# A change to a kernel

A Trainium2 kernel in Tile. Each change is traced through the code before it is run; then its result is given, and at the end why.

## The inputs

From the reference program:

~~~python
D_MODEL = 1024
BATCH = 1
SEQ = 1024
DEPTH = 1
DEC_BATCH = 1
DEC_SEQ = 64
PAST_LEN = 128
CHUNK = 64
PLE_DIM = 256
N_HEADS = 8
QK_NOPE = 64
QK_ROPE = 32
QK_DIM = QK_NOPE + QK_ROPE
V_DIM = 64
Q_LORA = 256
KV_LORA = 256
ROPE_THETA = 10000.0
ATTN_SCALE = QK_DIM ** -0.5
CONV_DIM = 512
CONV_W = 3
N_GROUPS = 4
EXPERTS_PER_GROUP = 8
N_EXPERTS = N_GROUPS * EXPERTS_PER_GROUP
TOP_K = 2
EXPERT_HIDDEN = 256
MOE_BLOCK = 128
Q_BLOCK = 128
EPS = 1e-6
IN_COLS = Q_LORA + KV_LORA + QK_ROPE + 3 * CONV_DIM + 2 * D_MODEL
kernel_name = "mla_shortconv_gated_hier_moe_stream_step"
_drawn_inputs = setup_inputs
def setup_inputs(seed: int = 0) -> dict:
    key = jax.random.key(seed)
    ks = jax.random.split(key, 32)
    L = DEPTH
    return {
        "x_prompt": _normal(ks[0], (BATCH, SEQ, D_MODEL), 1.0),
        "x_sample": _normal(ks[1], (DEC_BATCH, DEC_SEQ, D_MODEL), 1.0),
        "cache_kv_latent": _normal(ks[2], (L, DEC_BATCH, PAST_LEN, KV_LORA), 1.0),
        "cache_k_rope": _normal(ks[3], (L, DEC_BATCH, PAST_LEN, QK_ROPE), 1.0),
        "state_conv": _normal(ks[4], (L, DEC_BATCH, CONV_W - 1, CONV_DIM), 1.0),
        "p_prompt": _normal(ks[5], (L, BATCH, SEQ, PLE_DIM), 1.0),
        "p_sample": _normal(ks[6], (L, DEC_BATCH, DEC_SEQ, PLE_DIM), 1.0),
        "g_mix": _gain(ks[7], (L, D_MODEL)),
        "w_in": _normal(ks[8], (L, D_MODEL, IN_COLS), D_MODEL ** -0.5),
        "g_cq": _gain(ks[9], (L, Q_LORA)),
        "w_uq": _normal(ks[10], (L, Q_LORA, N_HEADS * QK_DIM), Q_LORA ** -0.5),
        "g_qn": _gain(ks[11], (L, QK_NOPE)),
        "g_qr": _gain(ks[12], (L, QK_ROPE)),
        "g_ckv": _gain(ks[13], (L, KV_LORA)),
        "w_ukv": _normal(ks[14], (L, KV_LORA, N_HEADS * (QK_NOPE + V_DIM)), KV_LORA ** -0.5),
        "g_kn": _gain(ks[15], (L, QK_NOPE)),
        "g_kr": _gain(ks[16], (L, QK_ROPE)),
        "w_oa": _normal(ks[17], (L, N_HEADS * V_DIM, D_MODEL), (N_HEADS * V_DIM) ** -0.5),
        "conv_w": _normal(ks[18], (L, CONV_W, CONV_DIM), CONV_W ** -0.5),
        "w_oc": _normal(ks[19], (L, CONV_DIM, D_MODEL), CONV_DIM ** -0.5),
        "w_o": _normal(ks[20], (L, D_MODEL, D_MODEL), D_MODEL ** -0.5),
        "g_ffn": _gain(ks[21], (L, D_MODEL)),
        "w_rg": _normal(ks[22], (L, D_MODEL, N_GROUPS), D_MODEL ** -0.5),
        "b_rg": _normal(ks[23], (L, N_GROUPS), 0.01),
        "w_re": _normal(ks[24], (L, D_MODEL, N_EXPERTS), D_MODEL ** -0.5),
        "b_re": _normal(ks[25], (L, N_EXPERTS), 0.01),
        "w1": _normal(ks[26], (L, N_EXPERTS, D_MODEL, EXPERT_HIDDEN), D_MODEL ** -0.5),
        "w3": _normal(ks[27], (L, N_EXPERTS, D_MODEL, EXPERT_HIDDEN), D_MODEL ** -0.5),
        "w2": _normal(ks[28], (L, N_EXPERTS, EXPERT_HIDDEN, D_MODEL), EXPERT_HIDDEN ** -0.5),
        "g_ple": _gain(ks[29], (L, D_MODEL)),
        "w_pg": _normal(ks[30], (L, D_MODEL, D_MODEL), D_MODEL ** -0.5),
        "w_ple": _normal(ks[31], (L, PLE_DIM, D_MODEL), PLE_DIM ** -0.5),
    }
def setup_inputs(seed=0):
    import zlib
    import numpy as np
    out = dict(_drawn_inputs(seed))
    spreads = {}
    factors = {'g_cq': 5.894,
     'g_qn': 7.779,
     'g_qr': 18.011,
     'g_kn': 5.203,
     'b_rg': 13.626,
     'g_ple': 7.122,
     'b_re': 3.454}
    for name, (base, spread) in spreads.items():
        noise = np.random.default_rng([zlib.crc32(name.encode()), seed]).standard_normal(out[name].shape)
        drawn = base * np.exp(spread * noise) if base else spread * noise
        out[name] = __import__('jax').numpy.asarray(drawn.astype(out[name].dtype))
    for name, factor in factors.items():
        out[name] = (out[name] * factor).astype(out[name].dtype)
    return out
~~~

## The kernel

This version passes the check below. Parts that the changes do not touch are left out, as marked.

~~~python
from contextlib import ExitStack
import concourse.bass as bass
import concourse.tile as tile
from concourse import mybir
from concourse._compat import with_exitstack
F32 = mybir.dt.float32
F32R = mybir.dt.float32r
BF16 = mybir.dt.bfloat16
I32 = mybir.dt.int32
AF = mybir.ActivationFunctionType
OP = mybir.AluOpType
AX = mybir.AxisListType
PSUM = bass.MemoryType.PSUM
T = 1088
NP = 1024
NS = 64
NT = 9
D = 1024
KD = 8
NH = 8
NK = 1216
NKP = 1280
EPS = 1e-6
SCALE = 96 ** -0.5
TB = 384
# ... lines 26 to 31 stand in the diff
NOROW = 2200.0
A2 = 2 * T
@with_exitstack
def body(ctx, tc, a):
    nc = tc.nc
    def pool(name, bufs=1, side=None, space=None):
# ... lines 38 to 43 left out
    def opened(*args, **kw):
        st = ExitStack()
        return st, st.enter_context(pool(*args, **kw))
    def hi(dst, src):
        nc.scalar.copy(dst, src)
    def lo(dst, src, h, eng=None):
        (eng or nc.vector).tensor_tensor(out=dst, in0=src, in1=h.bitcast(F32), op=OP.subtract)
    def mm3(ps, sh, sl, mh, ml, first, last):
        r = nc.tensor.matmul(ps, sh, mh, start=first, stop=False)
# ... lines 53 to 58 stand in the diff
        return raw
    def split(p, raw, shape, tag, bufs, eng=None):
        h = p.tile(shape, F32R, name=tag + "h", tag=tag + "h", bufs=bufs)
        l = p.tile(shape, F32R, name=tag + "l", tag=tag + "l", bufs=bufs)
        hi(h, raw)
        lo(l, raw, h[:], eng)
# ... lines 65 to 75 stand in the diff
    nc.gpsimd.memset(mhalf, -0.5)
    dram = ctx.enter_context(tc.tile_pool(name="dram", bufs=1, space=bass.MemoryType.DRAM))
    gscr = dram.tile([2, 8, 128, T], F32, name="gscr")
    qnd = [dram.tile([4, 128, n, 192], F32, name=f"qnd{n}{j}") for j, n in enumerate((4, 4, 1))]
    knd = [dram.tile([4, 128, n, 128], F32, name=f"knd{n}{j}") for j, n in enumerate((4, 4, 2))]
    ycd = dram.tile([8, 128, T - TB], F32, name="ycd")
    wsd = dram.tile([16, 2, 128, KD * 128], F32, name="wsd")
    vd = dram.tile([NH, 128, 10, 128], F32, name="vd")
    x1d = dram.tile([T, D], F32, name="x1d")
    h2d = dram.tile([T, D], F32, name="h2d")
    Yd = dram.tile([A2, D], F32, name="Yd")
    psA, pb = opened("pb", bufs=8, space=PSUM)
    def bank():
        return pb.tile([128, 512], F32, name="bk", tag="bk")
    hbs, hbp = opened("hTB")
    hB = [hbp.tile([128, KD, T - TB], F32R, name=f"hTB{n}") for n in "hl"]
    hs, hp = opened("hTA")
    hA = [hp.tile([128, KD, TB], F32R, name=f"hTA{n}") for n in "hl"]
# ... lines 94 to 99 left out
    zTh = zp.tile([128, 4, T], F32R, name="zTh")
    zTl = zp.tile([128, 4, T], F32R, name="zTl")
# ... lines 102 to 104 left out
    def g_load(g):
        wraw[g] = load(wp, [128, KD, 128], a["wing"][g], "w", 2)
    def g_split(g):
        wsp[g] = split(wp, wraw.pop(g), [128, KD, 128], "w", 2)
    def g_mm(ps, o, n, w, src, k0, k1, nk):
        xh, xl = src(o, n)
        r = [mm3(ps[:, :n], w[0][:, k], w[1][:, k], xh[:, k], xl[:, k], k == 0, k == nk - 1) for k in range(k0, k1)]
        return r[0]
    UW = T + 4
# ... lines 114 to 120 left out
    def ev_c(ct):
        csb = cp.tile([128, T], F32, name="csb", bufs=1)
# ... lines 123 to 161 left out
    xt_, hx_, rs_ = {}, {}, {}
    def A0(i):
        xt_[i] = load(xp, [128, D], a["x"][ROW0[i]:ROW0[i] + 128], "xt", 3)
    def A1(i):
        junk = xp.tile([128, D], F32, name="junk")
        ss = xp.tile([128, 1], F32, name="ss", bufs=3)
        nc.scalar.activation(junk, xt_[i], AF.Square, accum_out=ss)
        rs_[i] = xp.tile([128, 1], F32, name="rs", bufs=3)
# ... lines 170 to 188 left out
    def C(i):
        l0 = LO[i]
        c0 = ROW0[i] + l0
        n = 128 - l0
        for b in range(2):
            v = hb_[i][b].rearrange("p (j n) -> p j n", j=4)[:, :, l0:]
            xh, xl = hT(c0, n)
            hh = xh[:, 4 * b:4 * b + 4]
# ... lines 197 to 368 left out
    def L_stat(i):
        p1, p2 = st3[i]
        ss = lp.tile([128, 3], F32, name="ss3", bufs=2)
# ... lines 372 to 376 left out
        rs = lp.tile([128, 3], F32, name="rs3", bufs=2)
        rstd_c(rs, ss, cnorm[:, 16:19], 3)
        st3[i] += [rs, cq, ltk]
    def L_norm(i):
        p1, p2, rs, cq, ltk = st3[i]
        l0 = LO[i]
# ... lines 383 to 397 left out
        ps, ps2 = bank(), bank()
# ... lines 399 to 403 left out
    def L_ev(i):
        ps, ps2 = st3.pop(i)
        l0 = LO[i]
# ... lines 407 to 424 left out
    def q_a(i):
        xh, xl = cqT.pop(i)
        qn = hwp.tile([128, NH, 96], F32, name="qn")
        ss = hwp.tile([128, 16], F32, name="ssq")
# ... lines 429 to 436 left out
        rs = hwp.tile([128, 16], F32, name="rsq")
        rstd_c(rs, ss, cnorm[:, 0:16], 16)
        st4["q", i] = (ps2, rs, qn)
    def q_b(i):
        ps2, rs, qn = st4.pop(("q", i))
# ... lines 442 to 455 left out
    def kv_a(i):
# ... lines 457 to 465 left out
        ss = hwp.tile([128, 8], F32, name="ssk")
        nc.vector.tensor_reduce(out=ss, in_=kn, axis=AX.X, op=OP.add)
        rs = hwp.tile([128, 8], F32, name="rsk")
# ... lines 469 to 477 left out
    def kv_b(i):
        p, rs, kn = st4.pop(("k", i))
# ... lines 480 to 489 left out
    def fg_mm(j, c, k0):
# ... lines 491 to 496 left out
        first = g_mm(fps[j], o, n, fw[j], hT, k0, k0 + 2, KD)
        if pace:
            tc.add_manual_dep(first.ins, pace[-1].name,
# ... lines 500 to 598 left out
        ps = pT.tile([128, 512], F32, name="tp")
# ... lines 600 to 609 left out
        ps = pT.tile([128, 512], F32, name="tp")
# ... lines 611 to 620 left out
    UN = []
# ... lines 622 to 630 left out
    def u_S(u):
        h, i = UN[u]
        par = h % 2
        c0, nk, r0, _ = geo(i)
        nch = 1 if nk <= 512 else 2
        w = nk // nch
        ps = pS.tile([128, 2, 512], F32, name="S")
# ... lines 638 to 708 left out
    def u_out(h, po, c0, n):
# ... lines 710 to 714 left out
        nc.vector.tensor_tensor(out=aT[j][g, c0:c0 + n], in0=tmp[g, :n], in1=po[g, :n], op=OP.add)
# ... lines 716 to 723 left out
    for u in range(-3, NU + 1):
        if 0 <= u < NU:
            u_T(u)
        if u + 3 < NU:
            h3, i3 = UN[u + 3]
            first = u == -3 or UN[u + 2][0] != h3
            if first:
                while todo:
                    todo.pop(0)()
            u_S(u + 3)
            u_max(u + 3)
            if first and h3 + 1 < NH:
# ... lines 736 to 742 left out
        if todo and u >= 0:
            todo.pop(0)()
# ... lines 745 to 758 left out
    tab = ptab.tile([128, 64], F32, name="tab")
    fxs, fx = opened("flex")
    NHL, NY = 6, 3
# ... lines 762 to 768 stand in the diff
    wdma = []
    def w_dma(dst, src, eng=nc.sync):
        r = eng.dma_start(dst, src)
# ... lines 772 to 775 left out
        wdma.append(r.ins)
    def e_load(e, half=None, eng=nc.sync):
        for s in (0, 1) if half is None else (half,):
            t = slot(EP[e % len(EP)][s], [128, 3072], F32, "eraw")
            for j in range(3):
                w_dma(t[:, 1024 * j:1024 * j + 1024], a["we"][e, :, 3072 * s + 1024 * j:3072 * s + 1024 * j + 1024], eng)
            eraw[e, s] = t
    ys, yp = opened("ya", bufs=2)
    aTh, aTl = [], []
    for j in range(4):
        aTh.append(yp.tile([128, T], F32R, name=f"aTh{j}", bufs=1))
        aTl.append(yp.tile([128, T], F32R, name=f"aTl{j}", bufs=1))
    st6 = {}
    def y_load(d):
        st6["r", d] = load(yp, [128, 4, 128], a["woa"][:, d], "woa", 2)
        for s in range(2):
            st6["g", d, s] = load(yp, [128, T], gscr[s, d], "gm", 4)
    def y_split(d):
        st6["w", d] = split(yp, st6.pop(("r", d)), [128, 4, 128], "woa", 2)
    def y_ev(d, c, ps, o, n):
        mc, ga = st6["g", d, 0], st6["g", d, 1]
        g = ga[:, o:o + n]
# ... lines 798 to 804 stand in the diff
        for j in range(4):
            hi(aTh[j][:, o:o + n], aT[j][:, o:o + n])
            lo(aTl[j][:, o:o + n], aT[j][:, o:o + n], aTh[j][:, o:o + n])
    ats.close()
    lgp = ctx.enter_context(pool("lgp", side="right"))
    lg = lgp.tile([128, NT, 36], F32, name="lg")
    brt = lgp.tile([128, 36], F32, name="brt")
    gates = lgp.tile([128, 2, NT], F32, name="gates")
# ... lines 813 to 820 left out
    gplc = lgp.tile([128, KD], F32, name="gplc")
    M = lgp.tile([128, 2, NT, 32], BF16, name="M")
    rnk = lgp.tile([128, 2, NT], F32, name="rnk")
    slr = lgp.tile([128, 2, NT], F32, name="slr")
    mcf = lgp.tile([128, 32], BF16, name="mcf")
# ... lines 826 to 843 stand in the diff
        w = st6.pop(("w", d))
        for ci, (o, n) in enumerate(MCH):
            ps = bank()
            for k in range(4):
                mm3(ps[:, :n], w[0][:, k], w[1][:, k], aTh[k][:, o:o + n], aTl[k][:, o:o + n], k == 0, k == 3)
# ... lines 849 to 857 left out
            if ci == 2 and d == 4:
                nc.sync.dma_start(brt, a["gsm"][:, 576:612].to_broadcast([128, 36]))
# ... lines 860 to 865 left out
    fx2.append(fx2s.enter_context(pool("flex2")))
    xs2, xp2 = opened("xw")
    wbs, wbp = opened("woB")
# ... lines 869 to 875 stand in the diff
    wr = xp2.tile([128, KD, 36], F32, name="wrt")
    gcf = xp2.tile([128, KD], F32, name="gcf")
    nc.sync.dma_start(gffn, a["gbig"][1:2, :].to_broadcast([128, D]))
# ... lines 879 to 937 stand in the diff
        return x[:, :, None].to_broadcast([128, 4, 8])
    ed = edesc[:, None, :].to_broadcast([128, 4, 8])
    def route1(i):
        gl = lg[:, i, 0:4]
        el = lg[:, i, 4:36].rearrange("p (g e) -> p g e", g=4)
        d1, d2, oh1, oh2, es2 = (small(n, 4, 8, bufs=1) for n in ("d1", "d2", "oh1", "oh2", "es2"))
        wg, wm = small("wg", 4), small("wm", 1)
        wm1, wm2 = small("wm1", 4), small("wm2", 4)
        V_.tensor_reduce(out=m1[:, i], in_=el, axis=AX.X, op=OP.max)
        V_.tensor_reduce(out=gm[:, i:i + 1], in_=gl, axis=AX.X, op=OP.max)
        V_.tensor_tensor(out=d1, in0=el, in1=g4(m1[:, i]), op=OP.is_ge)
        V_.scalar_tensor_tensor(out=wg, in0=gl, scalar=gm[:, i:i + 1], in1=gdesc, op0=OP.is_ge, op1=OP.mult)
        V_.tensor_tensor(out=d1, in0=d1, in1=ed, op=OP.mult)
        V_.tensor_reduce(out=wm, in_=wg, axis=AX.X, op=OP.max)
        V_.tensor_reduce(out=wm1, in_=d1, axis=AX.X, op=OP.max)
        V_.tensor_scalar(out=goh[:, i], in0=gdesc, scalar1=wm, scalar2=val[:, i:i + 1], op0=OP.is_equal, op1=OP.mult)
        V_.tensor_tensor(out=oh1, in0=ed, in1=g4(wm1), op=OP.is_equal)
        V_.scalar_tensor_tensor(out=es2, in0=oh1, scalar=-1e30, in1=el, op0=OP.mult, op1=OP.add)
        V_.tensor_tensor(out=M[:, 0, i].rearrange("p (g e) -> p g e", g=4), in0=oh1, in1=g4(goh[:, i]), op=OP.mult)
        V_.tensor_reduce(out=m2[:, i], in_=es2, axis=AX.X, op=OP.max)
        V_.tensor_tensor(out=d2, in0=es2, in1=g4(m2[:, i]), op=OP.is_ge)
        V_.tensor_tensor(out=d2, in0=d2, in1=ed, op=OP.mult)
        V_.tensor_reduce(out=wm2, in_=d2, axis=AX.X, op=OP.max)
        V_.tensor_tensor(out=oh2, in0=ed, in1=g4(wm2), op=OP.is_equal)
        V_.tensor_tensor(out=M[:, 1, i].rearrange("p (g e) -> p g e", g=4), in0=oh2, in1=g4(goh[:, i]), op=OP.mult)
# ... lines 963 to 969 stand in the diff
        prk[i] = br
# ... lines 971 to 982 stand in the diff
        V_.tensor_reduce(out=rnk[:, :, i], in_=pr, axis=AX.X, op=OP.add)
        am = small("am", 2, CAP, dt=F32R, bufs=1)
        for k in range(2):
            V_.tensor_scalar(out=am[:, k], in0=rid[:, 0:CAP], scalar1=rnk[:, k, i:i + 1], scalar2=None,
                             op0=OP.is_equal)
        prk[i] = (am, prk[i])
    def route3(i):
# ... lines 990 to 1014 stand in the diff
    wpx = {}
    def e_hi(e, j):
        if e == NE and j >= NHL:
            for s in range(2):
                if s not in wpx:
                    wpx[s] = slot(SL["p"][s], [128, 3, 1024], F32R, "wpx")
# ... lines 1021 to 1025 left out
        raw = eraw[e, j // 3][:, 1024 * (j % 3):1024 * (j % 3) + 1024]
        if e == NE:
            nc.scalar.activation(h, raw, AF.Copy, scale=gplc[:, j:j + 1])
        else:
            hi(h, raw)
        wsl[e, j] = (h, l, raw)
    def e_lo(e, j, eng=None):
        h, l, raw = wsl[e, j]
        if e == NE:
            nc.vector.scalar_tensor_tensor(out=l, in0=raw, scalar=gplc[:, j:j + 1], in1=h.bitcast(F32), op0=OP.mult,
                                           op1=OP.subtract)
        else:
            lo(l, raw, h, eng)
        wsl[e, j] = (h, l)
# ... lines 1040 to 1059 stand in the diff
    xT, ab, act, aT2, yy = {}, {}, {}, {}, {}
    xgs = [xgp.tile([128, D], F32, name=f"xg{j}", bufs=1) for j in range(3)]
    def gather(buf, col):
        nc.gpsimd.indirect_dma_start(out=buf, out_offset=None, in_=h2d[:, :],
                                     in_offset=bass.IndirectOffsetOnAxis(ap=col, axis=0),
                                     bounds_check=T - 1, oob_is_err=False)
    def x_tr(e, buf, b, p, n):
        xTh = p.tile([128, 4, n], F32R, name=f"xTh{b}", bufs=1)
        xTl = p.tile([128, 4, n], F32R, name=f"xTl{b}", bufs=1)
        ps = bank()
        for j in range(4):
            k = 4 * b + j
            nc.tensor.transpose(ps[:, 128 * j:128 * j + n], buf[:n, 128 * k:128 * k + 128], ident[:n, :n])
        v = ps.rearrange("p (j n) -> p j n", j=4)[:, :, 0:n]
        hi(xTh[:, :, 0:n], v)
        lo(xTl[:, :, 0:n], v, xTh[:, :, 0:n])
        xT[e, b] = (xTh, xTl)
    def w13_mm(e, k0, k1, n):
        if k0 == 0:
            ab[e] = bank()
        for k in range(k0, k1):
            h, l = xT[e, k // 4]
            wh, wl_ = wsl[e, k // 2]
            c = slice(512 * (k % 2), 512 * (k % 2) + 512)
            mm3(ab[e][:n], h[:, k % 4, 0:n], l[:, k % 4, 0:n], wh[:, c], wl_[:, c], k == 0, k == KD - 1)
    def act_(e, p, n):
        sa = p.tile([128, 256], F32, name="sa", bufs=1)
        ps = ab.pop(e)
# ... lines 1088 to 1090 left out
    def a_tr(e, p, n):
        ps = bank()
        sa = act.pop(e)
        for j in range(2):
            nc.tensor.transpose(ps[:, 128 * j:128 * j + n], sa[:n, 128 * j:128 * j + 128], ident[:n, :n])
# ... lines 1096 to 1098 left out
        hi(ath[:, :, 0:n], v)
        lo(atl[:, :, 0:n], v, ath[:, :, 0:n])
        aT2[e] = (ath, atl)
    def w2_mm(e, b, p, n):
        if b == 0:
            yy[e] = p.tile([128, D], F32, name="y", bufs=NY)
        h, l = aT2[e]
        c = slice(512 * b, 512 * b + 512)
        ps = bank()
        for k in range(2):
            wh, wl_ = wsl[e, 4 + k]
            mm3(ps[:n], h[:, k, 0:n], l[:, k, 0:n], wh[:, c], wl_[:, c], k == 0, k == 1)
        nc.scalar.copy(yy[e][:n, c], ps[:n])
    def scatter(buf, col):
        nc.gpsimd.indirect_dma_start(out=Yd[:, :], out_offset=bass.IndirectOffsetOnAxis(ap=col, axis=0), in_=buf,
                                     in_offset=None, bounds_check=A2 - 1, oob_is_err=False)
# ... lines 1115 to 1121 stand in the diff
    order.close()
    eps_, ep = opened("moe", bufs=2)
    x_tr(0, xgs[0], 0, ep, CAP)
    x_tr(0, xgs[0], 1, ep, CAP)
    scr, pos = ep.tile([128, D], F32, name="y", bufs=NY), [0]
# ... lines 1127 to 1135 left out
    def gate_values():
        gd = small2(NT, 4)
        V_.tensor_tensor(out=gd, in0=lg[:, :, 0:4], in1=gm[:, :, None].to_broadcast([128, NT, 4]), op=OP.subtract)
        nc.scalar.activation(gd, gd, AF.Exp)
        gs = small2(NT)
        V_.tensor_reduce(out=gs, in_=gd, axis=AX.X, op=OP.add)
        p2 = small2(NT)
        V_.tensor_tensor(out=m2, in0=m2, in1=m1, op=OP.subtract)
        V_.tensor_tensor(out=m2, in0=m2, in1=goh, op=OP.mult)
        V_.tensor_reduce(out=p2, in_=m2, axis=AX.X, op=OP.add)
        nc.scalar.activation(p2, p2, AF.Exp)
        V_.scalar_tensor_tensor(out=gs, in0=p2, scalar=1.0, in1=gs, op0=OP.add, op1=OP.mult)
        V_.reciprocal(gates[:, 0], gs)
        V_.tensor_tensor(out=gates[:, 1], in0=gates[:, 0], in1=p2, op=OP.mult)
    def overflow_counts():
        ps = bank()
        nc.tensor.matmul(ps[:, 0:32], oneb, MCs[NT], start=True, stop=True)
        cnt = small2(32)
        V_.tensor_scalar(out=cnt, in0=ps[:, 0:32], scalar1=float(127 - CAP), scalar2=None, op0=OP.add)
        ci = small2(32, dt=I32)
        V_.tensor_copy(ci, cnt)
        V_.tensor_scalar(out=ci, in0=ci, scalar1=7, scalar2=None, op0=OP.arith_shift_right)
# ... lines 1158 to 1161 left out
        V_.tensor_tensor_scan(out=inc, data0=cnt, data1=ov, initial=0.0, op0=OP.mult, op1=OP.add)
        exc = small2(32)
        V_.tensor_tensor(out=exc, in0=inc, in1=ov, op=OP.subtract)
        ove = small2(NOV, 32, dt=BF16)
        V_.tensor_tensor(out=ove[0:1], in0=inc[0:1, None, :].to_broadcast([1, NOV, 32]),
                         in1=ovn[0:1, :, None].to_broadcast([1, NOV, 32]), op=OP.is_le)
        ovf = small2(24)
        V_.memset(ovf[0:1], 0.0)
        V_.tensor_reduce(out=ovf[0:1, 1:NOV + 1], in_=ove[0:1], axis=AX.X, op=OP.add)
        V_.tensor_scalar(out=ovf[0:1], in0=ovf[0:1], scalar1=31.0, scalar2=None, op0=OP.min)
# ... lines 1172 to 1174 left out
        V_.tensor_tensor(out=pr, in0=M.rearrange("p k t e -> p (k t) e"),
                         in1=exc[:, None, :].to_broadcast([128, 2 * NT, 32]), op=OP.mult)
        V_.tensor_reduce(out=slr.rearrange("p k t -> p (k t)"), in_=pr, axis=AX.X, op=OP.add)
        V_.scalar_tensor_tensor(out=slr, in0=slr, scalar=128.0, in1=rnk, op0=OP.mult, op1=OP.add)
        V_.tensor_scalar(out=slr, in0=slr, scalar1=float(1 - CAP), scalar2=None, op0=OP.add)
        V_.scalar_tensor_tensor(out=slr, in0=rnk, scalar=float(CAP), in1=slr, op0=OP.is_ge, op1=OP.mult)
        V_.tensor_scalar(out=slr, in0=slr, scalar1=-1.0, scalar2=None, op0=OP.add)
    gate_values()
    overflow_counts()
    PL = {}
    SL = dict(r=(8, 9), h=(7, 1), l=(0, 2), o=(8, 9, 5), w=(4, 5, 6), p=(3, 4), x=(None, 6, 0, 7, 1, 2, None, 6, 0))
    def pl_load(j):
        n = (T, D)[j]
        t = slot(SL["r"][j], [128, 2, n], F32, "plr")
        for k in range(2):
            w_dma(t[:, k], a[("pT", "wple")[j]][:, k])
        PL["r", j] = t
    def pl_split(j, k):
        n = (T, D)[j]
        if k == 0:
            PL["h", j] = slot(SL["h"][j], [128, 2, n], F32R, "plh")
            PL["l", j] = slot(SL["l"][j], [128, 2, n], F32R, "pll")
        hi(PL["h", j][:, k], PL["r", j][:, k])
# ... lines 1198 to 1213 stand in the diff
        for k in range(n):
            w_dma(t[:, 1024 * k:1024 * k + 1024], a["wpg"][:, 3 * s + k])
        eraw[NE, s] = t
    def late(e):
        if e + 6 < NE:
            e_load(e + 6)
# ... lines 1220 to 1227 left out
    for e in range(NE):
# ... lines 1229 to 1232 left out
        def some(n):
            for _ in range(n):
                if sp:
                    x = sp.pop(0)
# ... lines 1237 to 1244 left out
        if e >= 1:
            w2_mm(e - 1, 0, ep, CAP)
            w2_mm(e - 1, 1, ep, CAP)
            scatter(yy.pop(e - 1)[:CAP], idx[:CAP, 1, e - 1:e])
# ... lines 1249 to 1276 left out
    with tc.For_i(0, nov, 1) as i:
        ev = nc.values_load(ovi[0:1, bass.ds(i + 1, 1)], engines=(mybir.EngineType.SP,), min_val=0, max_val=NE - 1,
                            skip_runtime_bounds_check_because="bounded by a minimum on the chip")
        xgo = op_.tile([128, D], F32, name="xgo", tag="xyo")
        nc.gpsimd.memset(xgo, 0.0)
        rb = op_.tile([128, 128], F32, name="rb")
        V_.tensor_scalar(out=rb, in0=rid, scalar1=bs, scalar2=None, op0=OP.add)
        V_.tensor_scalar(out=bs, in0=bs, scalar1=128.0, scalar2=None, op0=OP.add)
        ps = bank()
# ... lines 1286 to 1291 left out
        V_.tensor_scalar(out=gs, in0=ps[:, 0:2], scalar1=NOROW, scalar2=None, op0=OP.add)
# ... lines 1293 to 1295 left out
        ab["o"] = bank()
        for k in range(KD):
            r = load(op_, [128, 512],
                     a["we"][bass.ds(ev, 1), :, 512 * k:512 * k + 512].rearrange("o p n -> p (o n)"), "ov", 1)
            wh, wl_ = split(op_, r, [128, 512], "ovs", 1)
            h, l = xT["o", k // 4]
            mm3(ab["o"], h[:, k % 4], l[:, k % 4], wh, wl_, k == 0, k == KD - 1)
        act_("o", op_, 128)
        a_tr("o", op_, 128)
        yo = op_.tile([128, D], F32, name="yo", tag="xyo")
        h, l = aT2["o"]
        pso = [bank(), bank()]
        for j in range(2):
            for b in range(2):
                c = 4096 + 1024 * j + 512 * b
                r = load(op_, [128, 512], a["we"][bass.ds(ev, 1), :, c:c + 512].rearrange("o p n -> p (o n)"), "ov", 1)
                wh, wl_ = split(op_, r, [128, 512], "ovs", 1)
                mm3(pso[b], h[:, j], l[:, j], wh, wl_, j == 0, j == 1)
        for b in range(2):
            nc.scalar.copy(yo[:, 512 * b:512 * b + 512], pso[b])
        scatter(yo, gs[:, 1:2])
    ops_.close()
    XY = {}
# ... lines 1319 to 1373 stand in the diff
    for i in range(4, NT):
        ple(i)
        if i == 6:
            f_tr(0)
# ... lines 1378 to 1402 left out
def pack(inp):
# ... lines 1404 to 1408 left out
    kp = lambda m: np.ascontiguousarray(m.reshape(m.shape[0] // 128, 128, m.shape[1]).transpose(1, 0, 2))
    off = [0, 256, 512, 544, 1056, 1568, 2080, 3104, 4128]
    groups = []
    for ct in range(4):
        for s in (4, 5, 3):
            groups.append((off[s] + 128 * ct))
# ... lines 1415 to 1421 left out
    A["wo"] = kp(f("w_o")[0])
# ... lines 1423 to 1425 left out
    A["platT"] = kp(np.ascontiguousarray(f("cache_kv_latent")[0, 0].T))
    A["pkpeT"] = np.ascontiguousarray(f("cache_k_rope")[0, 0].T)
    cl = lambda m: np.ascontiguousarray(m.T.reshape(4, 128, m.shape[0]).transpose(1, 0, 2))
# ... lines 1429 to 1433 left out
    A["gffnT"] = np.ascontiguousarray(f("g_ffn")[0].reshape(8, 128).T)
    A["gpleT"] = np.ascontiguousarray(f("g_ple")[0].reshape(8, 128).T)
    A["wr"] = kp(np.concatenate([f("w_rg")[0], f("w_re")[0]], 1))
# ... lines 1437 to 1442 left out
    A["pT"] = kp(np.ascontiguousarray(p.T))
    inv = (1.0 / (np.float32(10000.0) ** (np.arange(0, 32, 2, dtype=np.float32) / np.float32(32)))).astype(np.float32)
    pos = np.concatenate([np.arange(1024), 128 + np.arange(64)]).astype(np.float32)
    ang = pos[:, None] * inv[None]
    cs = np.concatenate([np.cos(ang), np.sin(ang)], 1).astype(np.float32)
    A["rope"] = np.ascontiguousarray(np.stack([cs[r:r + 128] for r in ROW0], 1))
    A["ident"] = np.eye(128, dtype=np.float32)
# ... lines 1450 to 1456 left out
    qm = np.zeros((16, T), np.float32)
# ... lines 1458 to 1461 left out
    rc[0, 0:4] = 4 - np.arange(4)
    rc[0, 4:12] = 8 - np.arange(8)
    rc[0, 12:140] = np.arange(128)
    rc[0, 140:162] = np.arange(22)
# ... lines 1466 to 1473 stand in the diff
    A["rt"] = rt
    A["tri"] = np.triu(np.ones((128, 128), np.float32), 1)
    A["kmask"] = np.stack([km, 0 * km])
    A["qmask"] = np.stack([qm, 0 * qm])
    return A
OUTS = {"o_y": (T, D), "o_lat": (T, 288), "o_conv": (128, 4, 4)}
def kernel(**inputs):
# ... lines 1481 to 1486 left out
    for name, v in arrays.items():
        v = np.ascontiguousarray(v)
        feed[f"in_{name}_dram"] = v
        aps[name] = nc.dram_tensor(f"in_{name}_dram", v.shape, mybir.dt.from_np(v.dtype), kind="ExternalInput").ap()
    for name, shape in OUTS.items():
        aps[name] = nc.dram_tensor(f"{name}_dram", shape, F32, kind="ExternalOutput").ap()
# ... lines 1493 to 1499 left out
    return (cp(y[:NP], 1, NP, D), cp(y[NP:], 1, NS, D),
            cp(lat[:NP, :256], 1, 1, NP, 256), cp(lat[:NP, 256:], 1, 1, NP, 32), cp(conv[0:2], 1, 1, 2, 512),
            cp(lat[NP:, :256], 1, 1, NS, 256), cp(lat[NP:, 256:], 1, 1, NS, 32), cp(conv[2:4], 1, 1, 2, 512))
~~~

## The check

Each version is built for the chip and then run in the instruction-level simulator with its race detector on. The run must end, and the outputs must be finite and agree with the reference within bounds. A version can fail by a data race, a semaphore race, a deadlock, NaN or inf, wrong values, a read of memory that it has not written, or a refusal by the build. The simulator fills memory that was never written with NaN and refuses most reads of bytes that still belong to an earlier tile. Tile gives a tile its slot at its first write; tiles of one tag take their slots in the order in which the code first writes them, while other ready work may be reordered; a deadlock over slots is found when the kernel is built.

## Change 1, to the kernel above

~~~diff
--- before.py
+++ after.py
@@ -26,6 +26,7 @@
 CH = ((0, 384), (384, 384), (768, 320))
 ROW0 = [128 * i for i in range(8)] + [960]
 LO = [0] * 8 + [64]
+TN = [128] * 8 + [64]
 NE = 32
 CAP = 96
 NOV = 22
@@ -53,6 +54,9 @@
         nc.tensor.matmul(ps, sh, ml, start=False, stop=False)
         nc.tensor.matmul(ps, sl, mh, start=False, stop=last)
         return r
+    def mm2(ps, st, mh, ml, first, last):
+        nc.tensor.matmul(ps, st, mh, start=first, stop=False)
+        nc.tensor.matmul(ps, st, ml, start=False, stop=last)
     def load(p, shape, src, tag, bufs):
         raw = p.tile(shape, F32, name=tag + "_r", tag=tag + "_r", bufs=bufs)
         nc.sync.dma_start(raw, src)
@@ -65,11 +69,11 @@
         return h, l
     def rstd(out, ss, scale, n):
         nc.gpsimd.tensor_scalar(out=out, in0=ss, scalar1=scale, scalar2=EPS, op0=OP.mult, op1=OP.add)
-        nc.gpsimd.tensor_tensor(out=out, in0=out, in1=mhalf[:, :n], op=OP.pow)
+        nc.gpsimd.tensor_tensor(out=out, in0=out, in1=mhalf[:out.shape[0], :n], op=OP.pow)
     def rstd_c(out, ss, cvec, n):
         nc.gpsimd.tensor_tensor(out=out, in0=ss, in1=cvec, op=OP.mult)
         nc.gpsimd.tensor_scalar(out=out, in0=out, scalar1=1.0, scalar2=EPS, op0=OP.mult, op1=OP.add)
-        nc.gpsimd.tensor_tensor(out=out, in0=out, in1=mhalf[:, :n], op=OP.pow)
+        nc.gpsimd.tensor_tensor(out=out, in0=out, in1=mhalf[:out.shape[0], :n], op=OP.pow)
     keep = ctx.enter_context(pool("keep"))
     ident = keep.tile([128, 128], F32, name="ident")
     mhalf = keep.tile([128, 16], F32, name="mhalf")
@@ -762,7 +766,7 @@
     def slot(j, shape, dt, name):
         return (fx if j < 8 else fx2[0]).tile(shape, dt, name=name, tag=f"fx{j}", bufs=1)
     fx2 = []
-    EP = ((0, 1), (2, 3), (8, 9), (4, 5), (6, 7))
+    EP = ((0, 1), (2, 3), (8, 9), (6, 7), (4, 5))
     MCH = ((0, 384), (384, 384), (768, 320))
     mT = [[slot(2 * c + s, [128, KD, 384], F32R, f"mT{c}{s}") for s in range(2)] for c in range(3)]
     eraw, wsl = {}, {}
@@ -798,7 +802,11 @@
         nc.vector.tensor_tensor(out=g, in0=g, in1=ps[:, :n], op=OP.mult)
         nc.gpsimd.tensor_tensor(out=g, in0=g, in1=mc[:, o:o + n], op=OP.add)
         hi(mT[c][0][:, d, 0:n], g)
-        lo(mT[c][1][:, d, 0:n], g, mT[c][0][:, d, 0:n])
+        if c < 2:
+            lo(mT[c][1][:, d, 0:n], g, mT[c][0][:, d, 0:n])
+        else:
+            lo(mT[2][1][:, d, 0:256], g[:, 0:256], mT[2][0][:, d, 0:256])
+            lo(mT[2][0][:, d, 320:384], g[:, 256:320], mT[2][0][:, d, 256:320])
     y_load(0)
     y_split(0)
     for o, n in MCH:
@@ -826,18 +834,22 @@
     trib = lgp.tile([128, 128], BF16, name="trib")
     oneb = lgp.tile([128, 128], BF16, name="oneb")
     nc.vector.memset(oneb, 1.0)
+    nc.vector.memset(lg[:, NT - 1], 0.0)
     was, wap = opened("woA", side="right")
     wo = {}
-    wos = [slot(6 + j, [128, 3, D], F32R, "wos") for j in range(2)]
+    wos = [slot(6 + j, [128, 6, 512], F32R, "wos") for j in range(2)]
     def wo_get(k, p=None):
         raw = load(wap, [128, D], a["wo"][:, k], "wo", 1)
-        if 4 <= k < 7:
-            h, l = wos[(2 * k - 8) // 3][:, (2 * k - 8) % 3], wos[(2 * k - 7) // 3][:, (2 * k - 7) % 3]
-            hi(h, raw)
-            lo(l, raw, h)
-            wo[k] = (h, l)
-        else:
-            wo[k] = split(p or wap, raw, [128, D], f"wo{k}", 1)
+        wo[k] = []
+        for b in range(2):
+            v = raw[:, 512 * b:512 * b + 512]
+            if b == 0 and k < 6:
+                h, l = wos[k // 3][:, 2 * (k % 3)], wos[k // 3][:, 2 * (k % 3) + 1]
+                hi(h, v)
+                lo(l, v, h)
+                wo[k].append((h, l))
+            else:
+                wo[k].append(split(p or wap, v, [128, 512], f"wo{k}{b}", 1))
     y_load(1)
     pend = None
     for d in range(8):
@@ -869,7 +881,8 @@
     gffn = xp2.tile([128, D], F32, name="gffn")
     x1_, rs_, h2_, hb6, prt = {}, {}, {}, {}, {}
     def o_load(i):
-        x1_[i] = load(xp2, [128, D], a["x"][ROW0[i]:ROW0[i] + 128], "x1", 2)
+        x1_[i] = (wbp if i == 6 else xp2).tile([128, D], F32, name="x1", bufs=1 if i == 6 else 2)
+        nc.sync.dma_start(x1_[i][:TN[i]], a["x"][128 * i:128 * i + TN[i]])
     wo_get(7, wbp)
     o_load(0)
     o_load(1)
@@ -879,59 +892,84 @@
     nc.sync.dma_start(wr, a["wr"])
     nc.sync.dma_start(gcf, a["gffnT"])
     nc.vector.tensor_tensor(out=wr, in0=wr, in1=gcf[:, :, None].to_broadcast([128, KD, 36]), op=OP.mult)
+    wrs = xp2.tile([128, KD, 2, 36], F32R, name="wrs")
+    nc.vector.tensor_copy(wrs[:, :, 0], wr)
+    lo(wrs[:, :, 1], wr, wrs[:, :, 0])
+    id2 = xp2.tile([72, 36], F32, name="id2")
+    nc.vector.tensor_tensor(out=id2, in0=ident[0:72, 0:36], in1=ident[0:72, 36:72], op=OP.add)
     tri = xp2.tile([128, 128], F32, name="tri")
     nc.sync.dma_start(tri, a["tri"])
     nc.vector.tensor_copy(trib, tri)
     pso = {}
     def o_mm(i, b, fill):
         c = min(i // 3, 2)
-        r0 = ROW0[i] - MCH[c][0]
+        r0 = 128 * i - MCH[c][0]
         mh, ml = mT[c]
         ps = pso[i, b] = bank()
         for k in range(KD):
-            mm3(ps, mh[:, k, r0:r0 + 128], ml[:, k, r0:r0 + 128], wo[k][0][:, 512 * b:512 * b + 512],
-                wo[k][1][:, 512 * b:512 * b + 512], k == 0, k == KD - 1)
+            wh, wl = wo[k][b]
+            if i < 8:
+                mm3(ps, mh[:, k, r0:r0 + 128], ml[:, k, r0:r0 + 128], wh, wl, k == 0, k == KD - 1)
+            else:
+                mm2(ps, mh[:, k, r0:r0 + 128], wh, wl, k == 0, k == KD - 1)
             for f, *args in fill.get(k, ()):
                 f(*args)
     def o_add(i, b):
         ps = pso.pop((i, b))
         x1 = x1_[i]
         c = slice(512 * b, 512 * b + 512)
-        nc.vector.tensor_tensor(out=x1[:, c], in0=x1[:, c], in1=ps, op=OP.add)
+        n = TN[i]
+        for o in range(0, 128, n):
+            nc.vector.tensor_tensor(out=x1[:n, c], in0=x1[:n, c], in1=ps[o:o + n], op=OP.add)
     def o_sq(i):
         h2 = xp2.tile([128, D], F32, name="h2", bufs=1)
         ss = xp2.tile([128, 1], F32, name="ss4", bufs=2)
-        nc.scalar.activation(h2, x1_[i], AF.Square, accum_out=ss)
+        n = TN[i]
+        nc.scalar.activation(h2[:n], x1_[i][:n], AF.Square, accum_out=ss[:n])
         rs_[i] = xp2.tile([128, 1], F32, name="rs4", bufs=2)
-        rstd(rs_[i], ss, 1.0 / D, 1)
+        rstd(rs_[i][:n], ss[:n], 1.0 / D, 1)
         h2_[i] = h2
     def o_h2(i):
         x1, h2 = x1_[i], h2_.pop(i)
-        r0, l0 = ROW0[i], LO[i]
-        nc.vector.scalar_tensor_tensor(out=h2, in0=x1, scalar=rs_[i], in1=gffn, op0=OP.mult, op1=OP.mult)
-        nc.sync.dma_start(h2d[r0 + l0:r0 + 128], h2[l0:])
-        nc.sync.dma_start(x1d[r0 + l0:r0 + 128], x1[l0:])
+        r0, n = 128 * i, TN[i]
+        nc.vector.scalar_tensor_tensor(out=h2[:n], in0=x1[:n], scalar=rs_[i][:n], in1=gffn[:n], op0=OP.mult,
+                                       op1=OP.mult)
+        nc.sync.dma_start(h2d[r0:r0 + n], h2[:n])
+        nc.sync.dma_start(x1d[r0:r0 + n], x1[:n])
     def o_tr(i, b):
         if b == 0:
-            hb6[i] = xp2.tile([128, KD, 128], F32, name="h2T", bufs=1)
-        ps = bank()
+            hb6[i] = [xp2.tile([128, KD, 128], F32R, name=f"h2T{x}", bufs=1) for x in "hl"]
+        ps, n = bank(), TN[i]
         for j in range(4):
             k = 4 * b + j
-            nc.tensor.transpose(ps[:, 128 * j:128 * j + 128], x1_[i][:, 128 * k:128 * k + 128], ident)
-        nc.scalar.copy(hb6[i][:, 4 * b:4 * b + 4].rearrange("p j n -> p (j n)"), ps)
+            nc.tensor.transpose(ps[:, 128 * j:128 * j + n], x1_[i][:n, 128 * k:128 * k + 128], ident[:n, :n])
+        h, l = (x[:, 4 * b:4 * b + 4, 0:n] for x in hb6[i])
+        v = ps.rearrange("p (j n) -> p j n", j=4)[:, :, 0:n]
+        hi(h, v)
+        lo(l, v, h)
     def o_rt(i, k0, k1):
         if k0 == 0:
             prt[i] = bank()
-        ps = prt[i]
+        ps, n = prt[i], TN[i]
         for k in range(k0, k1):
-            nc.tensor.matmul(ps[:, 0:36], hb6[i][:, k], wr[:, k], start=k == 0, stop=k == KD - 1)
+            nc.tensor.matmul(ps[0:72, 0:n], wrs[:, k].rearrange("p s n -> p (s n)"), hb6[i][0][:, k, 0:n],
+                             start=k == 0, stop=False, skip_group_check=True)
+            nc.tensor.matmul(ps[0:36, 0:n], wrs[:, k, 0], hb6[i][1][:, k, 0:n], start=False, stop=k == KD - 1,
+                             skip_group_check=True)
         if k1 == KD:
-            nc.vector.scalar_tensor_tensor(out=lg[:, i], in0=prt.pop(i)[:, 0:36], scalar=rs_.pop(i), in1=brt,
-                                           op0=OP.mult, op1=OP.add)
+            lgT = xp2.tile([72, 128], F32, name="lgT")
+            nc.scalar.copy(lgT[:, 0:n], prt.pop(i)[0:72, 0:n])
+            prt[i] = lgT
+    def o_lg(i):
+        ps, n = bank(), TN[i]
+        nc.tensor.matmul(ps[:n, 0:36], prt.pop(i)[:, 0:n], id2, start=True, stop=True)
+        nc.vector.scalar_tensor_tensor(out=lg[:n, i], in0=ps[:n, 0:36], scalar=rs_.pop(i)[:n], in1=brt[:n],
+                                       op0=OP.mult, op1=OP.add)
     V_ = nc.vector
     gdesc, edesc, rid, ovn = c1[:, 0:4], c1[:, 4:12], c1[:, 12:140], c1[:, 140:140 + NOV]
     val, tok4 = c2[:, 0], c2[:, 1:5].rearrange("p (k s) t -> p k s t", k=2)
     MCs, mss, prk = {0: None}, {}, {}
+    ORD = [0, 1, 2, 3, 4, 5, 8, 6, 7]
     def small(name, *sh, dt=F32, bufs=2):
         return xp2.tile([128] + list(sh), dt, name=name, bufs=bufs)
     def g4(x):
@@ -963,7 +1001,8 @@
         ms = small("ms", 32, dt=BF16)
         V_.tensor_tensor(out=ms, in0=M[:, 0, i], in1=M[:, 1, i], op=OP.add)
         mss[i] = ms
-        mc = mcf if i == NT - 1 else small("mc", 32, dt=BF16, bufs=3)
+        r = ORD.index(i)
+        mc = mcf if r == NT - 1 else small("mc", 32, dt=BF16, bufs=3)
         br = small("br", 2, 2, 32, dt=F32R, bufs=1)
         V_.tensor_tensor(out=br, in0=M[:, :, i, None, :].to_broadcast([128, 2, 2, 32]),
                          in1=tok4[:, :, :, i, None].to_broadcast([128, 2, 2, 32]), op=OP.mult)
@@ -971,12 +1010,12 @@
         if i == 0:
             V_.tensor_copy(mc, ms)
         else:
-            V_.tensor_tensor(out=mc, in0=MCs[i], in1=ms, op=OP.add)
-        MCs[i + 1] = mc
+            V_.tensor_tensor(out=mc, in0=MCs[r], in1=ms, op=OP.add)
+        MCs[r + 1] = mc
     def route2(i):
         ps = bank()
         if i:
-            nc.tensor.matmul(ps[:, 0:32], oneb, MCs[i], start=True, stop=False)
+            nc.tensor.matmul(ps[:, 0:32], oneb, MCs[ORD.index(i)], start=True, stop=False)
         nc.tensor.matmul(ps[:, 0:32], trib, mss[i], start=i == 0, stop=True)
         pr = small("pr", 2, 32)
         V_.tensor_tensor(out=pr, in0=M[:, :, i], in1=ps[:, None, 0:32].to_broadcast([128, 2, 32]), op=OP.mult)
@@ -990,25 +1029,48 @@
         am, br = prk.pop(i)
         for k in range(2):
             nc.tensor.matmul(tab[:CAP], am[:, k], br[:, k].rearrange("p s e -> p (s e)"), start=(i == 0 and k == 0),
-                             stop=(i == NT - 1 and k == 1), skip_group_check=True)
+                             stop=(i == ORD[-1] and k == 1), skip_group_check=True)
     ET = mybir.EngineType
     order = ExitStack()
     order.enter_context(tc.manual_schedule(engines={ET.PE, ET.DVE, ET.Activation, ET.Pool, ET.SP}))
-    for i in range(NT):
+    for i in range(6):
         p = i - 1
         o_mm(i, 0, {} if i == 0 else {
-            **({0: [(route3, i - 2)]} if i >= 2 else {}), 1: [(o_tr, p, 1), (o_h2, p)], 4: [(o_rt, p, 0, 2)],
-            5: [(o_rt, p, 2, 4)], 6: [(o_rt, p, 4, 6)], 7: [(o_rt, p, 6, 8), (route1, p)]})
+            **({0: [(route3, i - 2)]} if i >= 2 else {}), 1: [(o_tr, p, 1), (o_h2, p)], 4: [(o_rt, p, 0, 4)],
+            5: [(o_rt, p, 4, 8)], 7: [(o_lg, p), (route1, p)]})
         o_add(i, 0)
-        if 1 <= i < NT - 1:
+        if 1 <= i:
             o_load(i + 1)
-        if i in (3, 6):
-            e_load(i // 3 - 1)
+        if i == 5:
+            o_load(7)
+        if i == 3:
+            e_load(0)
         if i == 1:
             e_load(2)
         o_mm(i, 1, {**({5: [(route2, p)]} if i >= 1 else {}), 6: [(o_tr, i, 0)]})
         o_add(i, 1)
         o_sq(i)
+    e_load(1)
+    o_mm(6, 0, {0: [(route3, 4)], 1: [(o_tr, 5, 1), (o_h2, 5)], 4: [(o_rt, 5, 0, 4)], 5: [(o_rt, 5, 4, 8)],
+                7: [(o_lg, 5), (route1, 5)]})
+    o_add(6, 0)
+    o_load(8)
+    o_mm(7, 0, {5: [(route2, 5)]})
+    o_add(7, 0)
+    o_mm(8, 0, {0: [(route3, 5)]})
+    o_add(8, 0)
+    e_load(3)
+    o_mm(8, 1, {6: [(o_tr, 8, 0)]})
+    o_add(8, 1)
+    o_sq(8)
+    o_mm(6, 1, {1: [(o_tr, 8, 1), (o_h2, 8)], 3: [(o_rt, 8, 0, 8)],
+                5: [(o_lg, 8), (route1, 8)], 6: [(o_tr, 6, 0)]})
+    o_add(6, 1)
+    o_sq(6)
+    o_mm(7, 1, {1: [(o_tr, 6, 1), (o_h2, 6)], 2: [(route2, 8)], 3: [(o_rt, 6, 0, 8)], 4: [(route3, 8)],
+                5: [(o_lg, 6), (route1, 6)], 6: [(o_tr, 7, 0)]})
+    o_add(7, 1)
+    o_sq(7)
     wbs.close()
     was.close()
     whs, whp = opened("ewhl", side="right")
@@ -1040,20 +1102,22 @@
     def e_split(e, j):
         e_hi(e, j)
         e_lo(e, j)
-    e_load(3, 0)
-    o_tr(NT - 1, 1)
-    o_h2(NT - 1)
-    e_load(3, 1)
+    e_load(4, 0)
+    o_tr(7, 1)
+    o_h2(7)
+    e_load(4, 1)
     e_hi(0, 0)
     e_lo(0, 0, nc.gpsimd)
-    o_rt(NT - 1, 0, 8)
-    route3(NT - 2)
-    route1(NT - 1)
+    o_rt(7, 0, 8)
+    route2(6)
+    o_lg(7)
+    route3(6)
+    route1(7)
     for j in range(1, 6):
         e_hi(0, j)
     e_lo(0, 1, nc.gpsimd)
-    route2(NT - 1)
-    route3(NT - 1)
+    route2(7)
+    route3(7)
     V_.tensor_scalar(out=idx[:CAP].rearrange("p s e -> p (s e)"), in0=tab[:CAP], scalar1=NOROW, scalar2=None, op0=OP.add)
     xs2.close()
     xgs_, xgp = opened("xg")
@@ -1115,7 +1179,6 @@
     for e in range(3):
         nc.gpsimd.memset(xgs[e], 0.0)
         gather(xgs[e][:CAP], idx[:CAP, 0, e:e + 1])
-    e_load(4, eng=nc.gpsimd)
     e_load(5)
     for j in range(2, 6):
         e_lo(0, j)
@@ -1198,16 +1261,16 @@
         lo(PL["l", j][:, k], PL["r", j][:, k], PL["h", j][:, k])
     plo = {}
     def ple(i):
-        r0 = ROW0[i]
+        r0, n = 128 * i, TN[i]
         if i % 3 == 0:
             plo[i // 3] = slot(SL["o"][i // 3], [128, 3, D], F32, "plo")
         for b in range(2):
             ps = bank()
             c = slice(512 * b, 512 * b + 512)
             for k in range(2):
-                mm3(ps, PL["h", 0][:, k, r0:r0 + 128], PL["l", 0][:, k, r0:r0 + 128], PL["h", 1][:, k, c],
+                mm3(ps[:n], PL["h", 0][:, k, r0:r0 + n], PL["l", 0][:, k, r0:r0 + n], PL["h", 1][:, k, c],
                     PL["l", 1][:, k, c], k == 0, k == 1)
-            nc.scalar.copy(plo[i // 3][:, i % 3, c], ps)
+            nc.scalar.copy(plo[i // 3][:n, i % 3, c], ps[:n])
     def wpg_load(s):
         n = 3 if s < 2 else 2
         t = slot(SL["w"][s], [128, 1024 * n], F32, "eraw")
@@ -1319,55 +1382,65 @@
     def f_x(i, p=None):
         j = SL["x"][i]
         t = fp.tile([128, 3, D], F32, name="xy") if j is None else slot(j, [128, 3, D], F32, "xy")
-        r0 = ROW0[i]
-        nc.sync.dma_start(t[:, 0], x1d[r0:r0 + 128])
+        r0, n = 128 * i, TN[i]
+        nc.sync.dma_start(t[:n, 0], x1d[r0:r0 + n])
         XY[i] = t
     fs, fp = opened("tail", bufs=1)
     hT3 = [[fp.tile([128, KD, 128], F32R, name=f"hT3{n}") for n in "hl"],
                [wpx[1][:, x].rearrange("p (k n) -> p k n", k=KD) for x in (1, 2)]]
     F = {}
     def f_y(i):
-        r0 = ROW0[i]
+        r0, n = 128 * i, TN[i]
         for k in range(2):
-            nc.sync.dma_start(XY[i][:, 1 + k], Yd[T * k + r0:T * k + r0 + 128])
+            nc.sync.dma_start(XY[i][:n, 1 + k], Yd[T * k + r0:T * k + r0 + n])
     def f_comb(i):
-        xy = XY[i]
+        n = TN[i]
+        xy = XY[i][:n]
         x2 = xy[:, 0]
         for k in range(2):
-            nc.vector.scalar_tensor_tensor(out=x2, in0=xy[:, 1 + k], scalar=gates[:, k, i:i + 1], in1=x2,
+            nc.vector.scalar_tensor_tensor(out=x2, in0=xy[:, 1 + k], scalar=gates[:n, k, i:i + 1], in1=x2,
                                            op0=OP.mult, op1=OP.add)
-        ss = fp.tile([128, 1], F32, name="ss5", bufs=2)
+        ss = fp.tile([128, 1], F32, name="ss5", bufs=2)[:n]
         nc.scalar.activation(xy[:, 1], x2, AF.Square, accum_out=ss)
-        rs = fp.tile([128, 1], F32, name="rs5", bufs=4)
+        rs = fp.tile([128, 1], F32, name="rs5", bufs=4)[:n]
         rstd(rs, ss, 1.0 / D, 1)
         F[i] = [rs]
     def f_tr(i):
-        x2 = XY[i][:, 0]
+        n = TN[i]
+        x2 = XY[i][:n, 0]
         hh, hl = hT3[i % 2]
         for b in range(2):
             ps = bank()
             for j in range(4):
                 k = 4 * b + j
-                nc.tensor.transpose(ps[:, 128 * j:128 * j + 128], x2[:, 128 * k:128 * k + 128], ident)
-            v = ps.rearrange("p (j n) -> p j n", j=4)
-            hi(hh[:, 4 * b:4 * b + 4], v)
-            lo(hl[:, 4 * b:4 * b + 4], v, hh[:, 4 * b:4 * b + 4])
+                nc.tensor.transpose(ps[:, 128 * j:128 * j + n], x2[:, 128 * k:128 * k + 128], ident[:n, :n])
+            v = ps.rearrange("p (j n) -> p j n", j=4)[:, :, 0:n]
+            h = hh[:, 4 * b:4 * b + 4, 0:n]
+            hi(h, v)
+            lo(hl[:, 4 * b:4 * b + 4] if n == 128 else hh[:, 4 * b:4 * b + 4, n:], v, h)
         F[i] += [hh, hl]
     def f_mm(i, c0, n):
         rs, hh, hl = F[i]
-        x2 = XY[i][:, 0]
+        m = TN[i]
+        x2 = XY[i][:m, 0]
         c = slice(c0, c0 + n)
         ps = bank()[:, :n]
         for k in range(KD):
             wh, wl_ = wsl[NE, k]
-            mm3(ps, hh[:, k], hl[:, k], wh[:, c], wl_[:, c], k == 0, k == KD - 1)
-        sg = fp.tile([128, 512], F32, name="sg", bufs=2)[:, :n]
-        nc.scalar.activation(sg, ps, AF.Sigmoid, scale=rs)
-        nc.vector.tensor_tensor(out=sg, in0=sg, in1=plo[i // 3][:, i % 3, c], op=OP.mult)
+            if m == 128:
+                mm3(ps, hh[:, k], hl[:, k], wh[:, c], wl_[:, c], k == 0, k == KD - 1)
+            else:
+                mm2(ps, hh[:, k], wh[:, c], wl_[:, c], k == 0, k == KD - 1)
+        sg = fp.tile([128, 512], F32, name="sg", bufs=2)[:m, :n]
+        if m < 128:
+            nc.scalar.copy(sg, ps[m:])
+            nc.vector.tensor_tensor(out=sg, in0=sg, in1=ps[:m], op=OP.add)
+        nc.scalar.activation(sg, ps if m == 128 else sg, AF.Sigmoid, scale=rs)
+        nc.vector.tensor_tensor(out=sg, in0=sg, in1=plo[i // 3][:m, i % 3, c], op=OP.mult)
         nc.vector.tensor_tensor(out=x2[:, c], in0=sg, in1=x2[:, c], op=OP.add)
     def f_out(i, c=slice(0, D), eng=nc.gpsimd):
-        r0, l0 = ROW0[i], LO[i]
-        eng.dma_start(a["o_y"][r0 + l0:r0 + 128, c], XY[i][l0:, 0, c])
+        r0, n = 128 * i, TN[i]
+        eng.dma_start(a["o_y"][r0:r0 + n, c], XY[i][:n, 0, c])
     f_x(0), f_y(0)
     f_x(1), f_y(1)
     f_comb(0)
@@ -1466,8 +1539,8 @@
     A["rc"] = rc
     rt = np.zeros((128, 5, NT), np.float32)
     for i in range(NT):
-        t = ROW0[i] + np.arange(128)
-        v = np.arange(128) >= LO[i]
+        t = 128 * i + np.arange(128)
+        v = np.arange(128) < TN[i]
         rt[:, 0, i] = v
         for j, o in enumerate((0, 0, 0, T)):
             rt[:, 1 + j, i] = v * (t + o - NOROW)
~~~

### Trace

1. The diff in order.
- `TN`, `mm2` (two matmuls, stationary packed as hi|lo), and `mhalf[:out.shape[0], :n]` in `rstd` and `rstd_c`.
- `EP` entries 3 and 4 swap slots (4,5) and (6,7).
- `y_ev` puts chunk 2's last 64 low columns in `mT[2][0][:, d, 320:384]`.
- `lg[:, NT-1]` is zeroed. `wos` becomes [128,6,512] and `wo[k]` becomes a list of halves.
- `o_load` gives tile 6 a buffer in `wbp`. New tiles are `wrs`, `id2`, `h2Th`, `h2Tl` and `lgT`; `o_lg` is new.
- `ORD` reorders routing to 0..5, 8, 6, 7. The o-phase, its loads and its drain are reordered.
- `ple` and the `f_*` functions use `TN`. `rt` in `pack` is remasked.

2. Packed columns of tile 8. `hi(mT[c][0][:, d, 0:n], g)` with n = 320 writes columns 0..319. The two `lo` calls write `mT[2][1]` 0..255 and `mT[2][0]` 320..383. Tiles 6 and 7 read r0 = 0 and 128 from both tensors, all written. Tile 8 has r0 = 1024-768 = 256 and reads only `mh[:, k, 256:384]`, 64 hi then 64 lo. PSUM rows 0..63 hold hi·(wh+wl) and rows 64..127 hold lo·(wh+wl). `mT[2][1]` 256..383 is unwritten, and no line reads it.

3. `o_add` with n = 64 runs o = 0 and 64, adding `ps[0:64]` and `ps[64:128]` to `x1[:64]`. Is the start-64 operand legal beside start 0? Each instruction has one PSUM and one SBUF tensor. The Trainium skill's VectorE page ties both the hang and the compiler's refusal to two SBUF inputs, and there is only one here. For n = 128 only o = 0 runs.

4. `wos` indices. For k < 6 and b = 0 the pair is 2(k%3), 2(k%3)+1 in `wos[k//3]`: k=0 gives 0,1; k=2 gives 4,5; k=5 gives 4,5 of the second. Size is 6·512·4 = 12288 bytes, as before. Everything else goes through `split` under distinct tags `wo{k}{b}`. `wo_get` calls for k < 7 are left out, but they fill the same list.

5. Slot handovers in the manual schedule.
- `e_load(0)` at i=3 takes slots 0,1 (`mT[0]`, last read by `o_mm(2,1)`).
- `e_load(1)` after i=5 takes 2,3 (`mT[1]`, last read by `o_mm(5,1)`).
- `e_load(3)` now takes 6,7, the `wos` tiles, which hold only b = 0 halves. The b=0 calls end with `o_mm(8,0)`, directly before it.
- `e_load(4)` takes 4,5 (`mT[2]`), after `o_mm(7,1)`.
- `e_load(5)` takes 0,1 and waits for `e_lo(0, 2..5)` on DVE, which needs nothing from SP behind it.
No cycle appears.

6. `x1` buffers. The two xp2 slots serve 0,1,2,3,4,5,7,8. Tile 7 needs tile 4 gone: `(o_tr, 4, 1), (o_h2, 4)` sit in `o_mm(5,0)`, ahead of `o_load(7)`. Tile 8 needs tile 5 gone: its last uses are in `o_mm(6,0)`, ahead of `o_load(8)`. Tile 6's last uses are in `o_mm(7,1)`, before `wbs.close()`. The single `h2` alternates properly: sq5, h2 5, sq8, h2 8, sq6, h2 6, sq7, h2 7.

7. Partial columns before transposes. `o_tr(8,0)` in `o_mm(8,1)` needs columns 0..511, finished by `o_add(8,0)`. `o_tr(6,0)` in `o_mm(6,1)` follows `o_add(6,0)`; `o_tr(7,0)` in `o_mm(7,1)` follows `o_add(7,0)`. The b=1 transposes all follow `o_add(i,1)`. The single `h2Th/l` pair is reused only after the previous `o_rt`: rt5 before tr8, rt8 (k=3) before tr6 (k=6), rt6 (k=3) before tr7 (k=6).

8. Router accumulation. At k=0 `start` covers `ps[0:72]`; the second matmul adds to `ps[0:36]`. Can its quadrant rounding spoil rows 36..63? The PSUM page says the bits of a quadrant are set while inactive partitions keep their data. Those bits are already set, and later 72-row matmuls accumulate. Only one `start` occurs in the bank. Rows 0..35 get hi·hi plus hi·lo, rows 36..71 get lo·hi. `id2` has ones at p=c and p=c+36, so the F32 matmul in `o_lg` sums them. `stop` never covers rows 36..71, but both carry `skip_group_check`, and `stop` has no hardware effect.

9. Routing order. r for tile 8 is 6, tile 6 is 7, tile 7 is 8. `MCs[6]` after tile 5 feeds tile 8; `MCs[9]` is `mcf`, written at i=7 and read by `overflow_counts`. The single `br`: route3(4) before route1(5), route3(5) before route1(8), route3(8) at k=4 before route1(6) at k=5, route3(6) before route1(7). The single `am`: each route2 follows the preceding route3. `ms` and `mc` have spare slots. `tab` stops at i=7, the last route3. The single `lgT` is read by each `o_lg` before the next `o_rt`.

10. Invalid rows of tile 8. `lg[64:, 8]` is zero from the memset; `val` and `tok4` are zero for p >= 64 through `v = np.arange(128) < TN[i]`. M is then zero, and `gate_values` gets exp(0) = 1, with sum 4 per row. Everything is finite. Valid tokens sit on partitions 0..63 in `lg`, `gates` and `rt` alike.

11. Space in the o-phase, in bytes. fx 98304, fx2 24576, woA 4096+24576+8192 = 36864, woB 8192+4096 = 12288: 172032. xw: x1 8192, h2 4096, h2T 8192, gffn 4096, wrt 1152, wrs 2304, lgT 512, tri 512, `id2`, `gcf` and statistics about 320, route tiles about 3000: near 32400. Running total about 204400. The printed and inferable lgp tiles are near 5200, keep 576: about 210200 against about 212800. It is close but fits; some lgp declarations are left out, so some risk remains.

12. The swap in `EP` against `SL`. Expert 28 now holds 6,7 and expert 29 holds 4,5. `w=(4,5,6)` tiles may wait one expert longer on 4,5, while `h` on 7 is free earlier. Raw reads of expert 29 need neither of them. The `late` lines are left out; no cycle is visible.

13. Tail. `f_tr(8)` writes `hh[..., 0:64]` hi and `hh[..., 64:]` lo, so `mm2` reads 128 written columns. `scalar.copy(sg, ps[m:])` writes `sg[:64]`, then DVE adds `ps[:m]`: one PSUM tensor input each. `plo`, `XY`, `gates` and `rs` are all cut to `[:64]`, and the stores cover rows 1024..1087. `ple(8)` writes exactly the rows read.

14. `wrs` is written by a vector copy into F32R, with `lo` subtracting it back. The dropped lo·lo term is tiny for top-k selection. `out.shape[0]` is 128 for the whole tiles and 64 for slices, so the pow operands match.

15. Weighing. No fault was found. The riskiest new access is the packed read `mh[:, k, 256:384]`, closed by `lo(mT[2][0][:, d, 320:384], ...)`; next is the reuse of `wos` by `e_load(3)`, closed by its place after `o_mm(8, 0, ...)`. The leftover doubt is space and the unseen tail-slot order. The forecast is a pass.

Verdict before the run: it passes the check (chance of passing: 80 in 100).

### Result

The version passed the check.

## Why change 1 passed

A near version deadlocked:

~~~text
DeadlockException: Deadlock detected!
Tile br_9373 (needed by I-9374, InstTensorTensor from kernel.py::1005) is waiting for a slot of tag 'br' (without tag= or offset=, a tile's tag is its name) of pool 'xw' (bufs=1); all of that tag's slots are held by br_9271.
If the tiles on a line above must be live at the same time, raise bufs= for their tag or give some of them another tag.
  line 1564, in kernel: with tile.TileContext(nc, schedule_with_timeline_sim=True) as tc:
~~~

From that version to this one (the hunks that bear on the fault; 5 others are left out):

~~~diff
--- before.py
+++ after.py
@@ -1059,15 +1061,15 @@
     o_add(8, 0)
     e_load(3)
-    o_mm(6, 1, {0: [(o_tr, 6, 0)]})
+    o_mm(8, 1, {6: [(o_tr, 8, 0)]})
+    o_add(8, 1)
+    o_sq(8)
+    o_mm(6, 1, {1: [(o_tr, 8, 1), (o_h2, 8)], 3: [(o_rt, 8, 0, 8)],
+                5: [(o_lg, 8), (route1, 8)], 6: [(o_tr, 6, 0)]})
     o_add(6, 1)
     o_sq(6)
-    o_mm(7, 1, {1: [(o_tr, 6, 1), (o_h2, 6)], 4: [(o_rt, 6, 0, 4)], 5: [(o_rt, 6, 4, 8)],
-                7: [(o_lg, 6), (route1, 6), (o_tr, 7, 0)]})
+    o_mm(7, 1, {1: [(o_tr, 6, 1), (o_h2, 6)], 2: [(route2, 8)], 3: [(o_rt, 6, 0, 8)], 4: [(route3, 8)],
+                5: [(o_lg, 6), (route1, 6)], 6: [(o_tr, 7, 0)]})
     o_add(7, 1)
     o_sq(7)
-    o_mm(8, 1, {1: [(o_tr, 7, 1), (o_h2, 7)], 3: [(o_rt, 7, 0, 4)], 4: [(o_rt, 7, 4, 8)],
-                5: [(o_lg, 7), (route2, 6), (route1, 7), (o_tr, 8, 0)]})
-    o_add(8, 1)
-    o_sq(8)
     wbs.close()
     was.close()
@@ -1101,19 +1103,20 @@
         e_hi(e, j)
         e_lo(e, j)
-    o_tr(NT - 1, 1)
-    o_h2(NT - 1)
+    e_load(4, 0)
+    o_tr(7, 1)
+    o_h2(7)
+    e_load(4, 1)
     e_hi(0, 0)
     e_lo(0, 0, nc.gpsimd)
-    o_rt(NT - 1, 0, 8)
-    route3(NT - 3)
-    route2(NT - 2)
-    o_lg(NT - 1)
-    route1(NT - 1)
+    o_rt(7, 0, 8)
+    route2(6)
+    o_lg(7)
+    route3(6)
+    route1(7)
     for j in range(1, 6):
         e_hi(0, j)
     e_lo(0, 1, nc.gpsimd)
-    route2(NT - 1)
-    route3(NT - 2)
-    route3(NT - 1)
+    route2(7)
+    route3(7)
     V_.tensor_scalar(out=idx[:CAP].rearrange("p s e -> p (s e)"), in0=tab[:CAP], scalar1=NOROW, scalar2=None, op0=OP.add)
     xs2.close()
~~~

`br` has one slot in pool `xw`. `route1` writes it and only `route3` reads it, so each tile's `route3` must be issued before the next tile's write of `br`; inside `manual_schedule`, a `route3` written behind the next tile's `route1` deadlocks if PE work ahead of it waits for DVE work behind that write.

The near version wrote a `route3` behind the next tile's `route1` twice. `route1(6)` stood in `o_mm(7, 1)` and `route1(7)` in `o_mm(8, 1)`, but tile 6's `route3(NT - 3)` came only in the drain. There `route1(NT - 1)` also stood ahead of `route3(NT - 2)`. The message reports `br_9373` waiting while `br_9271` holds the only slot. It names no token tiles; 6 and 7 are likely, being the first such pair in the printed hunks.

The passing version moves tile 8 forward and puts a release before each reuse:
- `route3(4)` at k=0 of `o_mm(6, 0)`, `route1(5)` at k=7;
- `route3(5)` in `o_mm(8, 0)`, `route1(8)` in `o_mm(6, 1)`;
- `4: [(route3, 8)]`, then `5: [(o_lg, 6), (route1, 6)]` in `o_mm(7, 1)`;
- `route3(6)`, then `route1(7)` in the drain.

`ORD` keeps the running counts and the closing `stop` right for the order 8, 6, 7. The rule comes from the code's `bufs=1` and the message.

On a chip. No chip run of this version is shown, and a pass in the simulator leaves that open.

The trace in hindsight. Step 9 decided it: it lists the single `br` pair by pair, and every pair recounts correctly, as do its claims on `am`, `lgT` and the `ORD` indices. Step 15 ranked the packed read `mh[:, k, 256:384]` and the `wos` reuse as riskiest, while the near version failed on `br`, which step 9 had closed. Step 11 partly guessed the `lgp` and route-tile sizes; the build settles that the pools fit. Steps 4 and 12 leaned on left-out `wo_get` calls and `late` lines; the pass settles that no slot cycle arises there.

To carry over. When per-tile stages are reordered inside a manual schedule, list for every `bufs=1` tag the last reader of one tile and the first writer of the next in issue order, through the drain after the loop too.
